# A change to a kernel

A Trainium2 kernel in Tile. Each change is traced through the code before it is run; then its result is given, and at the end why.

## The reference

~~~python
import jax, jax.numpy as jnp
from jax import lax
import numpy as np
D_MODEL = 1024
BATCH = 1
SEQ = 4096
DEPTH = 1
DEC_BATCH = 8
DEC_SEQ = 16
PAST_LEN = 1024
CHUNK = 64
MIX_WIDTH = D_MODEL
POOL_WINDOWS = (2, 4, 8, 16)
POOL_GROUP_DIM = D_MODEL // 16
POOL_WIDTH = len(POOL_WINDOWS) * POOL_GROUP_DIM
POOL_HIST = max(POOL_WINDOWS) - 1
CONV_WIDTH = 3 * D_MODEL // 8
CONV_K = 3
CONV_HIST = CONV_K - 1
GMLP_WIDTH = 3 * D_MODEL // 8
GMLP_HEADS = 6
GMLP_HEAD_DIM = GMLP_WIDTH // GMLP_HEADS
GMLP_CHUNK = 128
SPLIT_SIZES = (POOL_WIDTH, POOL_WIDTH,
               CONV_WIDTH, CONV_WIDTH, CONV_WIDTH, CONV_WIDTH,
               GMLP_WIDTH, GMLP_WIDTH, GMLP_WIDTH)
PROJ_WIDTH = sum(SPLIT_SIZES)
EPS = 1e-6
kernel_name = "hybrid_pool_conv_gmlp_stream_step"
def rmsnorm(x, g):
    x32 = x.astype(jnp.float32)
    y = x32 * lax.rsqrt(jnp.mean(x32 * x32, axis=-1, keepdims=True) + EPS)
    return (y * g.astype(jnp.float32)).astype(x.dtype)
def layernorm(x, g, b):
    x32 = x.astype(jnp.float32)
    mu = jnp.mean(x32, axis=-1, keepdims=True)
    var = jnp.mean(jnp.square(x32 - mu), axis=-1, keepdims=True)
    y = (x32 - mu) * lax.rsqrt(var + EPS)
    return (y * g.astype(jnp.float32) + b.astype(jnp.float32)).astype(x.dtype)
def pool_mix(p, hist, pos0, w_pool, pool_scale):
    L = p.shape[1]
    full = jnp.concatenate([hist, p], axis=1)
    cs = jnp.cumsum(full.astype(jnp.float32), axis=1)
    cs = jnp.pad(cs, ((0, 0), (1, 0), (0, 0)))
    pos = pos0 + jnp.arange(L, dtype=jnp.int32)
    outs = []
    for g, w in enumerate(POOL_WINDOWS):
        sl = slice(g * POOL_GROUP_DIM, (g + 1) * POOL_GROUP_DIM)
        wsum = cs[:, POOL_HIST + 1:, sl] - cs[:, POOL_HIST + 1 - w:POOL_HIST + 1 - w + L, sl]
        cnt = jnp.minimum(pos + 1, w).astype(jnp.float32)
        d = (wsum / cnt[None, :, None]).astype(p.dtype) - p[..., sl]
        outs.append(jnp.einsum('bld,de->ble', d, w_pool[g]))
    out = jnp.concatenate(outs, axis=-1) * pool_scale
    return out, full[:, -POOL_HIST:]
def conv_mix(q, hist, w_conv):
    L = q.shape[1]
    full = jnp.concatenate([hist, q], axis=1)
    out = sum(w_conv[k] * full[:, k:k + L] for k in range(CONV_K))
    return out, full[:, -CONV_HIST:]
def gmlp_mix(u, v, w_s, b_s):
    B, L, _ = v.shape
    n = min(L, GMLP_CHUNK)
    blk = jnp.arange(n) // CHUNK
    mask = blk[None, :] <= blk[:, None]
    w = jnp.where(mask[None], w_s[:, :n, :n], 0)
    vh = v.reshape(B, L // n, n, GMLP_HEADS, GMLP_HEAD_DIM)
    mixed = jnp.einsum('hts,bcshd->bcthd', w, vh) + b_s[:, :n].T[None, None, :, :, None]
    return u * mixed.reshape(B, L, GMLP_WIDTH)
def layer(x, c, pool_hist, conv_hist, pos0, norm_g, w_ada, b_ada, w_in, w_pool, pool_scale,
          w_conv, v_norm_g, v_norm_b, w_s, b_s, w_out):
    mod = jax.nn.silu(c) @ w_ada + b_ada
    shift, scale, gate = jnp.split(mod, 3, axis=-1)
    h = rmsnorm(x, norm_g) * (1 + scale[:, None]) + shift[:, None]
    z = h @ w_in
    p, z_pool, gb, gc, hx, z_conv, u, v, z_gmlp = jnp.split(
        z, list(np.cumsum(SPLIT_SIZES)[:-1]), axis=-1)
    y_pool, new_pool = pool_mix(p, pool_hist, pos0, w_pool, pool_scale)
    y_conv, new_conv = conv_mix(gc * hx, conv_hist, w_conv)
    vn = layernorm(v, v_norm_g, v_norm_b)
    y_gmlp = gmlp_mix(u, vn, w_s, b_s)
    y = jnp.concatenate([y_pool * jax.nn.silu(z_pool),
                         gb * y_conv * jax.nn.silu(z_conv),
                         y_gmlp * jax.nn.silu(z_gmlp)], axis=-1) @ w_out
    return x + gate[:, None] * y, new_pool, new_conv, vn
def setup_inputs(seed: int = 0) -> dict:
    key = jax.random.key(seed)
    ks = jax.random.split(key, 20)
    nrm = lambda k, s, sc: jax.random.normal(k, s, jnp.float32) * sc
    D = D_MODEL
    return {
        "x_prompt": nrm(ks[0], (BATCH, SEQ, D), 1.0),
        "x_sample": nrm(ks[1], (DEC_BATCH, DEC_SEQ, D), 1.0),
        "state_pool": nrm(ks[2], (DEPTH, DEC_BATCH, POOL_HIST, POOL_WIDTH), 1.0),
        "state_conv": nrm(ks[3], (DEPTH, DEC_BATCH, CONV_HIST, CONV_WIDTH), 1.0),
        "c_prompt": nrm(ks[4], (BATCH, D), 1.0),
        "c_sample": nrm(ks[5], (DEC_BATCH, D), 1.0),
        "norm_g": 1.0 + nrm(ks[6], (DEPTH, D), 0.05),
        "w_ada": nrm(ks[7], (DEPTH, D, 3 * D), 0.5 * D ** -0.5),
        "b_ada": nrm(ks[8], (DEPTH, 3 * D), 0.02),
        "w_in": nrm(ks[9], (DEPTH, D, PROJ_WIDTH), D ** -0.5),
        "w_pool": nrm(ks[10], (DEPTH, len(POOL_WINDOWS), POOL_GROUP_DIM, POOL_GROUP_DIM), POOL_GROUP_DIM ** -0.5),
        "pool_scale": 1.0 + nrm(ks[11], (DEPTH, POOL_WIDTH), 0.1),
        "w_conv": nrm(ks[12], (DEPTH, CONV_K, CONV_WIDTH), CONV_K ** -0.5),
        "v_norm_g": 1.0 + nrm(ks[13], (DEPTH, GMLP_WIDTH), 0.05),
        "v_norm_b": nrm(ks[14], (DEPTH, GMLP_WIDTH), 0.02),
        "w_s": nrm(ks[15], (DEPTH, GMLP_HEADS, GMLP_CHUNK, GMLP_CHUNK), GMLP_CHUNK ** -0.5),
        "b_s": 1.0 + nrm(ks[16], (DEPTH, GMLP_HEADS, GMLP_CHUNK), 0.1),
        "w_out": nrm(ks[17], (DEPTH, MIX_WIDTH, D), MIX_WIDTH ** -0.5),
        "final_norm_g": 1.0 + nrm(ks[18], (D,), 0.05),
    }
def reference(x_prompt, x_sample, state_pool, state_conv, c_prompt, c_sample, norm_g, w_ada, b_ada,
              w_in, w_pool, pool_scale, w_conv, v_norm_g, v_norm_b, w_s, b_s, w_out, final_norm_g):
    xp, xs = x_prompt, x_sample
    zero_pool = jnp.zeros((xp.shape[0], POOL_HIST, POOL_WIDTH), xp.dtype)
    zero_conv = jnp.zeros((xp.shape[0], CONV_HIST, CONV_WIDTH), xp.dtype)
    pool_p, conv_p, pool_s, conv_s, v_s = [], [], [], [], []
    for l in range(DEPTH):
        params = (norm_g[l], w_ada[l], b_ada[l], w_in[l], w_pool[l], pool_scale[l], w_conv[l],
                  v_norm_g[l], v_norm_b[l], w_s[l], b_s[l], w_out[l])
        xp, npool, nconv, _ = layer(xp, c_prompt, zero_pool, zero_conv, 0, *params)
        pool_p.append(npool)
        conv_p.append(nconv)
        xs, npool, nconv, vrows = layer(xs, c_sample, state_pool[l], state_conv[l], PAST_LEN, *params)
        pool_s.append(npool)
        conv_s.append(nconv)
        v_s.append(vrows)
    y_prompt = rmsnorm(xp, final_norm_g)
    y_sample = rmsnorm(xs, final_norm_g)
    return (y_prompt, y_sample, jnp.stack(pool_p), jnp.stack(conv_p), jnp.stack(pool_s),
            jnp.stack(conv_s), jnp.stack(v_s))
_drawn_inputs = setup_inputs
def setup_inputs(seed=0):
    import zlib
    import numpy as np
    out = dict(_drawn_inputs(seed))
    spreads = {}
    factors = {'state_pool': 3.742, 'pool_scale': 6.36, 'v_norm_b': 2.963, 'b_s': 4.077}
    for name, (base, spread) in spreads.items():
        noise = np.random.default_rng([zlib.crc32(name.encode()), seed]).standard_normal(out[name].shape)
        drawn = base * np.exp(spread * noise) if base else spread * noise
        out[name] = __import__('jax').numpy.asarray(drawn.astype(out[name].dtype))
    for name, factor in factors.items():
        out[name] = (out[name] * factor).astype(out[name].dtype)
    return out
~~~

## The kernel

This version passes the check below.

~~~python
from contextlib import ExitStack
import numpy as np
import concourse.bass as bass
import concourse.tile as tile
from concourse import bass_isa, mybir
from concourse._compat import with_exitstack
from concourse.masks import make_identity
F32 = mybir.dt.float32
F16 = mybir.dt.float16
BF16 = mybir.dt.bfloat16
I32 = mybir.dt.int32
AF = mybir.ActivationFunctionType
ALU = mybir.AluOpType
AX = mybir.AxisListType
RED = bass_isa.ReduceOp
P = 128
D = 1024
KT = D // P
SEQ = 4096
NB = 8
ND = 16
TB = 2
BT = TB * P
NPB = SEQ // BT
EPS = 1e-6
WINDOWS = (2, 4, 8, 16)
HIST = 15
MAGIC = 0x5F3759DF
PARTS = ((0, 0), (0, 1), (1, 0))
COLS = dict(p=0, zp=256, gb=512, gc=896, hx=1280, zc=1664, u=2048, v=2432, zg=2816)
class Blk:
    def __init__(self, i):
        self.i = i
        self.dec = i == NPB
        self.n = P if self.dec else BT
        self.tt = self.n // P
        self.last = i == NPB - 1
@with_exitstack
def trunk_kernel(ctx, tc, x, xs, xT, xsT, cT, wada, bada, badag, ng, win, wout, wpool, pscale, wconv,
                 lng, lnb, lngr, lnbr, wsT, wsS, bsr, bsS, fg, stp, stc, csel, cexp, ccnt, cinv,
                 y, ys, npp, ncp, nps, ncs, nvs):
    nc = tc.nc
    gsd = nc.dram_tensor("gate_s", (P, D), F32, kind="Internal").ap()
    pool = lambda name, bufs, **kw: ctx.enter_context(tc.tile_pool(name=name, bufs=bufs, **kw))
    wts = pool("wts", 1)
    con = pool("con", 1)
    hlp = pool("hlp", 2)
    yfp = pool("yfp", 1)
    xp = pool("xp", 4)
    tp = pool("tp", 2)
    sm = pool("sm", 3)
    psp = pool("psp", 8, space=bass.MemoryType.PSUM)
    def psum(name):
        return psp.tile([P, 512], F32, tag="ps", name=name)
    def pow2(m, inv, s):
        a = sm.tile([P, 1], F32, tag="p2a", name="p2a")
        nc.vector.tensor_scalar(a, m, 1e-30, None, ALU.max)
        b = sm.tile([P, 1], I32, tag="p2b", name="p2b")
        nc.vector.tensor_scalar(b, a.bitcast(I32), 0x7F800000, None, ALU.bitwise_and)
        nc.vector.tensor_scalar(inv, b.bitcast(F32), 2.0 ** -14, None, ALU.mult)
        nc.vector.reciprocal(s, inv)
    def rsqrt(v, n):
        def new(name):
            return temp(name, n) if n > 8 else sm.tile([P, n], F32, tag=name, name=name)
        t = new("rs_t").bitcast(I32)
        nc.vector.tensor_scalar(t, v.bitcast(I32), 1, None, ALU.logical_shift_right)
        r = new("rs_r")
        nc.vector.tensor_scalar(r.bitcast(I32), t, -1, MAGIC, ALU.mult, ALU.add)
        for _ in range(3):
            q = new("rs_q")
            nc.vector.tensor_tensor(q, r, r, ALU.mult)
            nc.vector.tensor_tensor(q, q, v, ALU.mult)
            nc.vector.tensor_scalar(q, q, -0.5, 1.5, ALU.mult, ALU.add)
            r2 = new("rs_r")
            nc.vector.tensor_tensor(r2, r, q, ALU.mult)
            r = r2
        return r
    def allmax(m, name):
        o = sm.tile([P, 1], F32, tag="am_" + name, name="am_" + name)
        nc.gpsimd.partition_all_reduce(o, m, P, RED.max)
        return o
    def split(dst_hi, dst_lo, src, s, pool=False):
        if pool:
            nc.gpsimd.tensor_scalar(dst_hi, src, s, 1.0, ALU.mult, ALU.mult)
        else:
            nc.scalar.activation(dst_hi, src, AF.Identity, scale=s)
        nc.vector.scalar_tensor_tensor(dst_lo, src, s, dst_hi, ALU.mult, ALU.subtract)
    def bound(out, src, junk):
        nc.scalar.activation(junk.bitcast(BF16), src, AF.Abs, accum_out=out)
    def absmax(out, src, axis=AX.X):
        nc.vector.tensor_reduce(out, src, axis, ALU.max, apply_absolute_value=True)
    def temp(name, n, dtype=F32):
        return tp.tile([P, BT], dtype, tag="tt", name=name, bufs=9)[:, :n]
    def wide(name):
        return tp.tile([P, 2 * BT], F32, tag="xk", name=name, bufs=3)
    def seg(ap, f=ND):
        return ap.rearrange("p (s f) -> p s f", f=f)
    ident = con.tile([P, P], F32, name="ident")
    make_identity(nc, ident)
    def load(ap, shape, name):
        t = con.tile(shape, F32, name=name)
        nc.sync.dma_start(t, ap)
        return t
    c_sb = load(cT, [P, KT, 32], "c_sb")
    sel = load(csel, [P, NB + 1], "sel")
    ba = load(bada, [P, 24], "ba")
    g_in = load(ng, [P, KT], "g_in")
    def xrows(k, t):
        return xs if k.dec else x[(k.i * TB + t) * P:(k.i * TB + t + 1) * P, :]
    def load_stats(k):
        ss = sm.tile([P, k.tt], F32, tag="ss", name="ss")
        for t in range(k.tt):
            xt = xp.tile([P, D], F32, tag="x", name="xt")
            nc.sync.dma_start(xt, xrows(k, t))
            nc.scalar.activation(xt, xt, AF.Square, accum_out=ss[:, t:t + 1])
        v = sm.tile([P, k.tt], F32, tag="msq", name="msq")
        nc.vector.tensor_scalar(v, ss, 1.0 / D, EPS, ALU.mult, ALU.add)
        return rsqrt(v, k.tt)
    blocks = [Blk(i) for i in range(NPB + 1)]
    order = [(g, j) for j in range(2) for g in ("gc", "hx", "gb", "zc")] + [("v", 0), ("p", 0), ("p", 1)]
    order += [(g, 2) for g in ("gc", "hx", "gb", "zc")] + [("zp", 0), ("zp", 1)]
    order += [(g, j) for j in range(3) for g in ("u", "zg")]
    width = lambda f: 3 if f[0] == "v" else 1
    slot = {f: sum(map(width, order[:i])) for i, f in enumerate(order)}
    NW, AHEAD = 25, 8
    wall = wts.tile([P, NW + 8, 2 * KT * P], F16, name="wall")
    def parts(at, n):
        return wall[:, at:at + n, :].rearrange("p n c -> p (n c)").rearrange("p (a k c) -> p a k c", a=2, k=KT)
    def raw(at, n=1):
        return wall[:, at:at + n, :].rearrange("p n c -> p (n c)").bitcast(F32).rearrange("p (k c) -> p k c", k=KT)
    def w_load(f):
        for i in range(width(f)):
            nc.sync.dma_start(raw(slot[f] + i + AHEAD), win[COLS[f[0]] // P + f[1] + i])
    nc.scalar.activation(c_sb, c_sb, AF.Silu)
    nc.vector.tensor_scalar(ba[:, 8:16], ba[:, 8:16], 1.0, None, ALU.add)
    def ada_load(ch):
        st = raw(NW + 4 * (ch % 2), 4)
        for q in range(2):
            nc.sync.dma_start(st[:, 4 * q:4 * q + 4, :], wada[ch, :, 4 * q:4 * q + 4, :])
        return st
    def ada_chunk(st):
        ps = psum("ps_ada")
        for k in range(KT):
            j = 32 * (k % 4)
            nc.tensor.matmul(ps[j:j + 32, :], c_sb[:, k, :], st[:, k, :], start=k < 4, stop=k >= 4,
                             tile_position=(0, j))
        t = wide("t_ada")
        nc.scalar.copy(t, ps)
        return t
    Am = con.tile([P, KT, NB + 1], F32, name="Am")
    Bm = con.tile([P, KT, NB + 1], F32, name="Bm")
    ih = con.tile([P, 1], F32, name="ih")
    sh = con.tile([P, 1], F32, name="sh")
    def hprep(b, r):
        n = b.n
        ps = psum("ps_r")
        for t in range(b.tt):
            nc.tensor.transpose(ps[:, t * P:(t + 1) * P], r[:, t:t + 1].broadcast_to([P, P]), ident)
        h = hlp.tile([P, 2, KT, BT], F16, tag="hl", name="h")
        for k2 in range(KT // 2):
            xk = wide("xk")[:, :2 * n].rearrange("p (a b) -> p a b", a=2)
            nc.sync.dma_start(xk, xsT[:, 2 * k2:2 * k2 + 2, :] if b.dec else xT[b.i, :, 2 * k2:2 * k2 + 2, :])
            for e in range(2):
                k = 2 * k2 + e
                t = temp("ht", n)
                hi, lo = h[:, 0, k, :n], h[:, 1, k, :n]
                if not b.dec:
                    A, B = Am[:, k, NB:NB + 1], Bm[:, k, NB:NB + 1]
                    nc.vector.scalar_tensor_tensor(t, xk[:, e, :], A, ps[:, :n], ALU.mult, ALU.mult)
                    nc.scalar.activation(hi, t, AF.Identity, bias=B)
                    nc.vector.scalar_tensor_tensor(lo, t, B, hi, ALU.add, ALU.subtract)
                else:
                    sh3 = [P, NB, ND]
                    A = Am[:, k, 0:NB].unsqueeze(2).broadcast_to(sh3)
                    B = Bm[:, k, 0:NB].unsqueeze(2).broadcast_to(sh3)
                    nc.vector.tensor_tensor(seg(t), seg(xk[:, e, :]), A, ALU.mult)
                    nc.vector.tensor_tensor(t, t, ps[:, :n], ALU.mult)
                    nc.vector.tensor_tensor(seg(t), seg(t), B, ALU.add)
                    nc.scalar.copy(hi, t)
                    nc.vector.tensor_tensor(lo, t, hi, ALU.subtract)
        return h
    def normalise0(x0):
        ones = wide("ones")[:, :P]
        nc.vector.memset(ones, 1.0)
        ps = psum("ps_r")[:, :BT]
        for q in range(2):
            sq = xp.tile([P, 4, BT], F32, tag="x", name="sq")
            nc.scalar.activation(sq, x0[:, 4 * q:4 * q + 4, :], AF.Square)
            for k in range(4):
                nc.tensor.matmul(ps, ones, sq[:, k, :], start=q == 0 and k == 0, stop=q == 1 and k == 3)
        v = temp("msq", BT)
        nc.vector.tensor_scalar(v, ps, 1.0 / D, EPS, ALU.mult, ALU.add)
        r = rsqrt(v, BT)
        nc.vector.tensor_tensor(x0, x0, r.unsqueeze(1).broadcast_to([P, KT, BT]), ALU.mult)
    def hprep0(x0):
        h = hlp.tile([P, 2, KT, BT], F16, tag="hl", name="h")
        for k in range(KT):
            t = x0[:, k, :]
            nc.vector.tensor_scalar(t, t, Am[:, k, NB:NB + 1], Bm[:, k, NB:NB + 1], ALU.mult, ALU.add)
            nc.scalar.copy(h[:, 0, k, :], t)
            (nc.gpsimd if k % 2 else nc.vector).tensor_tensor(h[:, 1, k, :], t, h[:, 0, k, :], ALU.subtract)
        return h
    w_hl, w_inv = {}, {}
    def prep_w(f):
        n = width(f)
        m = sm.tile([P, 3], F32, tag="wm", name="wm")
        w = parts(slot[f], n)
        sts = []
        for i in range(n):
            st = raw(slot[f] + i + AHEAD)
            cols = slice(i * P, (i + 1) * P)
            bound(m[:, i:i + 1], st, w[:, 0, :, cols])
            sts.append((st, cols))
        m1 = m[:, 0:1]
        if n > 1:
            m1 = sm.tile([P, 1], F32, tag="wm1", name="wm1")
            nc.vector.tensor_reduce(m1, m[:, 0:n], AX.X, ALU.max)
        inv = con.tile([P, 1], F32, name=f"winv_{f[0]}{f[1]}")
        s = sm.tile([P, 1], F32, tag="ws", name="ws")
        pow2(allmax(m1, "w"), inv, s)
        for i, (st, cols) in enumerate(sts):
            split(w[:, 0, :, cols], w[:, 1, :, cols], st, s, pool=(slot[f] + i) % 4 > 0)
        w_hl[f], w_inv[f] = w, inv
    def prep_next():
        if len(w_hl) < len(order):
            prep_w(order[len(w_hl)])
    def small_weights():
        g = {}
        g["wpool"] = load(wpool, [P, 2, P], "wpool_sb")
        g["pscale"] = load(pscale, [P, 2], "pscale_sb")
        g["wconv"] = load(wconv, [P, 3, 3], "wconv_sb")
        g["stc"] = load(stc, [P, 3, NB, 2], "stc_sb")
        g["cinv"] = load(cinv, [P, 2], "cinv_sb")
        g["ccnt"] = load(ccnt, [P, 2, ND], "ccnt_sb")
        lg = load(lng, [P, 6], "lng_sb")
        lb = load(lnb, [P, 6], "lnb_sb")
        g["qh"] = con.tile([P, 3, 2], F32, name="qh")
        g["ph"] = con.tile([P, 2, HIST], F32, name="ph")
        nc.vector.memset(g["qh"], 0.0)
        nc.vector.memset(g["ph"], 0.0)
        g["lg"], g["lb"] = lg, lb
        return g
    def mixer(g, dec):
        st = xp.tile([P, 6, P], F32, tag="x", name="st_ws")
        nc.sync.dma_start(st, wsS if dec else wsT)
        if not dec:
            nc.vector.memset(st[64:128, :, 0:64], 0.0)
        m = sm.tile([P, 1], F32, tag="wsm", name="wsm")
        absmax(m, st, AX.XY)
        inv = sm.tile([P, 1], F32, tag="wsi", name="wsi")
        s = sm.tile([P, 1], F32, tag="wss", name="wss")
        pow2(allmax(m, "ws"), inv, s)
        w = con.tile([P, 2, 6, P], F16, tag="ws", name="ws")
        split(w[:, 0], w[:, 1], st, s)
        gc = con.tile([P, 6], F32, tag="wsg", name="wsg")
        nc.vector.tensor_scalar(gc, g["lg"], inv, 2.0 ** -10, ALU.mult, ALU.mult)
        bias = con.tile([P, 6, P], F32, tag="wsb", name="wsb")
        nc.sync.dma_start(bias, (bsS if dec else bsr).broadcast_to([P, 6, P]))
        ones = wide("ones")[:, :P]
        nc.vector.memset(ones, 1.0)
        for i in range(2):
            ps = psum("ps_rs")
            nc.tensor.matmul(ps[:, 0:384], ones, st[:, 3 * i:3 * i + 3, :], start=True, stop=True)
            for j in range(3):
                e = 3 * i + j
                nc.vector.scalar_tensor_tensor(bias[:, e, :], ps[:, j * P:(j + 1) * P], g["lb"][:, e:e + 1],
                                               bias[:, e, :], ALU.mult, ALU.add)
        return w, gc, bias
    def gates(hf, st, g):
        t = ada_chunk(st)
        hs = slice(hf * 512, hf * 512 + 512)
        ex = wide("ex")[:, :2 * P].rearrange("p (a b) -> p a b", a=2)
        nc.sync.dma_start(ex, cexp)
        for i in range(2):
            gt = g["gp"][:, hs] if i == 0 else wide("gate_s")
            nc.sync.dma_start(gt, badag[:, hs].broadcast_to([P, 512]))
            ps = psum("ps_gate")
            nc.tensor.matmul(ps, ex[:, i, :], t, start=True, stop=True)
            nc.vector.tensor_tensor(gt, ps, gt, ALU.add)
            if i:
                nc.scalar.dma_start(gsd[:, hs], gt)
    def out_weights(hf, g):
        m = sm.tile([P, 4], F32, tag="wom", name="wom")
        w = parts(NW + 4 * hf, 4)
        sts = []
        for q in range(4):
            st = xp.tile([P, 2, 512], F32, tag="x", name="st_wo")
            nc.sync.dma_start(st, wout[hf, :, 2 * q:2 * q + 2, :])
            bound(m[:, q:q + 1], st, w[:, 0, 2 * q:2 * q + 2, :])
            sts.append(st)
        m1 = sm.tile([P, 1], F32, tag="wm1", name="wm1")
        nc.vector.tensor_reduce(m1, m, AX.X, ALU.max)
        inv = con.tile([P, 1], F32, name=f"woinv{hf}")
        s = sm.tile([P, 1], F32, tag="ws", name="ws")
        pow2(allmax(m1, "w"), inv, s)
        for q in range(4):
            split(w[:, 0, 2 * q:2 * q + 2, :], w[:, 1, 2 * q:2 * q + 2, :], sts[q], s)
        g["w"].append(w)
        g["inv"].append(inv)
    def use(b, f):
        if b.i == 0:
            while len(w_hl) < min(order.index(f) + 3, len(order)):
                prep_next()
            nc.vector.tensor_tensor(w_inv[f], w_inv[f], ih, ALU.mult)
        return w_hl[f]
    def proj(b, f, h):
        n = b.n
        w = use(b, f)
        ps = psum(f"z_{f[0]}")[:, :n]
        i = 0
        for k in range(KT):
            for a, c in PARTS:
                nc.tensor.matmul(ps, w[:, a, k, :], h[:, c, k, :n], start=i == 0, stop=i == 3 * KT - 1)
                i += 1
        return ps
    state = {}
    def finish(k, a, s, ya, ym):
        n = a.shape[1]
        nc.vector.tensor_tensor(ya[:, k, :n], a, s, ALU.mult)
        absmax(ym[:, k:k + 1], ya[:, k, :n])
    def conv_tile(b, j, h, ya, ym):
        G = state["G"]
        n = b.n
        wc = G["wconv"]
        ps = proj(b, ("gc", j), h)
        gc = temp("gc", n)
        nc.scalar.activation(gc, ps, AF.Identity, scale=w_inv[("gc", j)])
        ps = proj(b, ("hx", j), h)
        ci = w_inv[("hx", j)]
        q = tp.tile([P, BT + 2], F32, tag="q", name="q", bufs=2)
        c = temp("c", n)
        if not b.dec:
            q, cv, gv, pv = q[:, :n + 2], c, gc, ps
            at = lambda i: q[:, i:i + n]
            hist = q[:, 0:2]
            nc.gpsimd.tensor_copy(hist, G["qh"][:, j, :])
        else:
            q = q[:, :NB * (ND + 2)].rearrange("p (s f) -> p s f", f=ND + 2)
            cv, gv, pv = seg(c), seg(gc), seg(ps)
            at = lambda i: q[:, :, i:i + ND]
            nc.gpsimd.tensor_copy(q[:, :, 0:2], G["stc"][:, j])
        nc.vector.scalar_tensor_tensor(at(2), pv, ci, gv, ALU.mult, ALU.mult)
        if b.dec:
            nc.scalar.dma_start(ncs[:, j], q[:, :, ND:])
        else:
            nc.gpsimd.tensor_copy(G["qh"][:, j, :], q[:, n:n + 2])
        nc.scalar.activation(cv, at(2), AF.Identity, scale=wc[:, j, 2:3])
        for i in (1, 0):
            nc.vector.scalar_tensor_tensor(cv, at(i), wc[:, j, i:i + 1], cv, ALU.mult, ALU.add)
        ps = proj(b, ("gb", j), h)
        nc.vector.scalar_tensor_tensor(c, ps, w_inv[("gb", j)], c, ALU.mult, ALU.mult)
        ps = proj(b, ("zc", j), h)
        s = temp("sz", n)
        nc.scalar.activation(s, ps, AF.Silu, scale=w_inv[("zc", j)])
        finish(2 + j, c, s, ya, ym)
    def pool_in(b, i, h):
        G = state["G"]
        n = b.n
        ps = proj(b, ("p", i), h)
        wi = w_inv[("p", i)]
        d = temp("d", n)
        def ext(name):
            t = tp.tile([P, BT + 16], F32, tag="pw", name=name, bufs=5)
            return t[:, :n + 16] if not b.dec else t[:, :NB * 32].rearrange("p (s f) -> p s f", f=32)
        pe = ext("pe")
        cut = (lambda t, a, z=None: t[:, a:z]) if not b.dec else (lambda t, a, z=None: t[:, :, a:z])
        if not b.dec:
            nc.gpsimd.tensor_copy(pe[:, 1:16], G["ph"][:, i, :])
            nc.scalar.activation(pe[:, 16:], ps, AF.Identity, scale=wi)
            nc.gpsimd.tensor_copy(G["ph"][:, i, :], pe[:, n + 1:])
            dv = d
        else:
            nc.sync.dma_start(pe[:, :, 1:16], stp[:, i])
            nc.scalar.activation(pe[:, :, 16:], seg(ps), AF.Identity, scale=wi)
            nc.scalar.dma_start(nps[:, i], pe[:, :, 17:])
            dv = seg(d)
        depth = (2, 4)[i]
        sums, lo = [pe], 1
        for e in range(depth):
            w = 1 << e
            lo += w
            s = ext("pw")
            nc.gpsimd.tensor_tensor(cut(s, lo), cut(sums[-1], lo), cut(sums[-1], lo - w, -w), ALU.add)
            sums.append(s)
        for e, rows in ((depth - 1, slice(0, 64)), (depth, slice(64, 128))):
            s = sums[e]
            nc.vector.scalar_tensor_tensor(dv[rows], cut(s, 16)[rows], G["cinv"][rows, i:i + 1],
                                           cut(pe, 16)[rows], ALU.mult, ALU.subtract)
            if b.i == 0:
                f = sm.tile([P, ND], F32, tag="cf", name="cf")
                nc.vector.tensor_tensor(f[rows], s[rows, 16:32], G["ccnt"][rows, i, :], ALU.mult)
                nc.vector.tensor_tensor(d[rows, 0:ND], f[rows], pe[rows, 16:32], ALU.subtract)
        return d
    def pool_out(b, i, d, h, ya, ym):
        G = state["G"]
        n = b.n
        psd = psum("ps_pl")[:, :n]
        nc.tensor.matmul(psd, G["wpool"][:, i, :], d, start=True, stop=True)
        ps = proj(b, ("zp", i), h)
        s = temp("sz", n)
        nc.scalar.activation(s, ps, AF.Silu, scale=w_inv[("zp", i)])
        nc.vector.scalar_tensor_tensor(ya[:, i, :n], psd, G["pscale"][:, i:i + 1], s, ALU.mult, ALU.mult)
        absmax(ym[:, i:i + 1], ya[:, i, :n])
    def gmlp_v(b, h):
        f = ("v", 0)
        w, c = use(b, f), w_inv[f]
        vh = tp.tile([P, 2, 6, b.tt, 64], F16, tag="vh", name="vh", bufs=1)
        st = sm.tile([P, TB, 6], F32, tag="bst", name="bst")
        mv = sm.tile([P, TB, 2], F32, tag="bmv", name="bmv")
        pss = []
        for t in range(b.tt):
            ps = psum("z_v")[:, :384]
            i = 0
            for k in range(KT):
                for a, e in PARTS:
                    nc.tensor.matmul(ps, h[:, a, k, t * P:(t + 1) * P], w[:, e, k, :], start=i == 0, stop=i == 3 * KT - 1)
                    i += 1
            nc.vector.bn_stats(st[:, t, :], ps)
            nc.vector.bn_aggr(mv[:, t, :], st[:, t, :])
            pss.append(ps)
        tt = b.tt
        var = sm.tile([P, tt], F32, tag="var", name="var")
        nc.vector.tensor_scalar(var, mv[:, :tt, 1], c, c, ALU.mult, ALU.mult)
        nc.vector.tensor_scalar(var, var, EPS, None, ALU.add)
        r = rsqrt(var, tt)
        a = sm.tile([P, tt], F32, tag="va", name="va")
        nb = sm.tile([P, tt], F32, tag="vb", name="vb")
        nc.vector.tensor_scalar(a, r, c, 2.0 ** 10, ALU.mult, ALU.mult)
        nc.vector.tensor_tensor(nb, mv[:, :tt, 0], a, ALU.mult)
        nc.vector.tensor_scalar(nb, nb, -1.0, None, ALU.mult)
        for t in range(tt):
            v = tp.tile([P, 384], F32, tag="v32", name="v32", bufs=2)
            nc.vector.tensor_scalar(v, pss[t], a[:, t:t + 1], nb[:, t:t + 1], ALU.mult, ALU.add)
            v3 = seg(v, 64)
            nc.scalar.copy(vh[:, 0, :, t, :], v3)
            nc.vector.tensor_tensor(vh[:, 1, :, t, :], v3, vh[:, 0, :, t, :], ALU.subtract)
            if b.dec:
                gb = xp.tile([P, 2, 384], F32, tag="x", name="gb_ln")
                nc.sync.dma_start(gb[:, 0, :], lngr.broadcast_to([P, 384]))
                nc.sync.dma_start(gb[:, 1, :], lnbr.broadcast_to([P, 384]))
                vn = tp.tile([P, 384], F32, tag="v32", name="vn", bufs=2)
                nc.vector.scalar_tensor_tensor(vn, v, 2.0 ** -10, gb[:, 0, :], ALU.mult, ALU.mult)
                nc.vector.tensor_tensor(vn, vn, gb[:, 1, :], ALU.add)
                nc.scalar.dma_start(nvs, vn)
        return vh
    def gmlp_mix(b, i, vh):
        G = state["G"]
        ps = psum("ps_mix")
        m = temp("mix", b.n)
        w, gc, bias = G["mixer"]
        for e in range(2):
            hd = 2 * i + e
            o = ps[:, e * P:(e + 1) * P]
            for n, (a, c) in enumerate(PARTS):
                st = vh[:, a, hd, :, :] if not b.dec else vh[:, a, 2 * i:2 * i + 2, 0, :]
                nc.tensor.matmul(o, st, w[:, c, hd, :], start=n == 0, stop=n == 2)
            to = slice(64 * e, 64 * e + 64)
            for t in range(b.tt):
                of = to if b.dec else slice(64 * t, 64 * t + 64)
                nc.vector.scalar_tensor_tensor(m[to, t * P:(t + 1) * P], o[of], gc[of, hd:hd + 1],
                                               bias[of, hd, :], ALU.mult, ALU.add)
        return m
    def gmlp_out(b, i, m, h, ya, ym):
        n = b.n
        ps = proj(b, ("u", i), h)
        nc.vector.scalar_tensor_tensor(m, ps, w_inv[("u", i)], m, ALU.mult, ALU.mult)
        ps = proj(b, ("zg", i), h)
        s = temp("sz", n)
        nc.scalar.activation(s, ps, AF.Silu, scale=w_inv[("zg", i)])
        finish(5 + i, m, s, ya, ym)
    def in_block(b, h):
        ya = yfp.tile([P, KT, BT], F32, tag="y", name="ya")
        ym = sm.tile([P, KT], F32, tag="ym", name="ym")
        if b.i == 0:
            state["G"] = small_weights()
            state["O"] = O = {"w": [], "inv": [], "gp": con.tile([P, D], F32, name="gate_p")}
            O["fg"] = con.tile([P, D], F32, name="fgain")
        conv_tile(b, 0, h, ya, ym)
        conv_tile(b, 1, h, ya, ym)
        if b.i == 1:
            gates(0, ada_st.pop(0), state["O"])
            out_weights(0, state["O"])
        vh = gmlp_v(b, h)
        if b.i == 0:
            state["G"]["mixer"] = mixer(state["G"], False)
        if b.dec:
            state["G"]["mixer"] = mixer(state["G"], True)
        ds = [pool_in(b, i, h) for i in range(2)]
        conv_tile(b, 2, h, ya, ym)
        if b.i == 1:
            gates(1, ada_st.pop(0), state["O"])
            out_weights(1, state["O"])
        for i in range(2):
            pool_out(b, i, ds[i], h, ya, ym)
        if b.i == 0:
            nc.sync.dma_start(O["fg"], fg.broadcast_to([P, D]))
            state["h"] = hprep(blocks[1], load_stats(blocks[1]))
        for i in range(3):
            m = gmlp_mix(b, i, vh)
            gmlp_out(b, i, m, h, ya, ym)
        if b.last:
            nc.scalar.dma_start(npp, state["G"]["ph"])
            nc.scalar.dma_start(ncp, state["G"]["qh"])
        m1 = sm.tile([P, 1], F32, tag="ym1", name="ym1")
        nc.vector.tensor_reduce(m1, ym, AX.X, ALU.max)
        iy = sm.tile([P, 1], F32, tag="iy", name="iy")
        sy = sm.tile([P, 1], F32, tag="sy", name="sy")
        pow2(allmax(m1, "y"), iy, sy)
        return ya, iy, sy
    def split_y(b, ya, sy):
        yh = hlp.tile([P, 2, KT, BT], F16, tag="hl", name="yh")
        for k in range(KT):
            split(yh[:, 0, k, :b.n], yh[:, 1, k, :b.n], ya[:, k, :b.n], sy)
        return yh
    def out_block(b, yh, iy):
        O = state["O"]
        io = sm.tile([P, 2], F32, tag="io", name="io")
        for hf in range(2):
            nc.vector.tensor_tensor(io[:, hf:hf + 1], iy, O["inv"][hf], ALU.mult)
        gate = O["gp"]
        if b.dec:
            gate = xp.tile([P, D], F32, tag="x", name="gate_s")
            nc.sync.dma_start(gate, gsd)
        for t in range(b.tt):
            xt = xp.tile([P, D], F32, tag="x", name="xr")
            nc.sync.dma_start(xt, xrows(b, t))
            for hf in range(2):
                ps = psum("ps_o")
                w = O["w"][hf]
                i = 0
                for k in range(KT):
                    for a, c in PARTS:
                        nc.tensor.matmul(ps, yh[:, a, k, t * P:(t + 1) * P], w[:, c, k, :], start=i == 0, stop=i == 3 * KT - 1)
                        i += 1
                hs = slice(hf * 512, hf * 512 + 512)
                nc.vector.scalar_tensor_tensor(ps, ps, io[:, hf:hf + 1], gate[:, hs], ALU.mult, ALU.mult)
                nc.vector.tensor_tensor(xt[:, hs], ps, xt[:, hs], ALU.add)
            ss = sm.tile([P, 1], F32, tag="oss", name="oss")
            junk = wide("junk")
            nc.scalar.activation(junk.bitcast(BF16), xt, AF.Square, accum_out=ss)
            v = sm.tile([P, 1], F32, tag="omsq", name="omsq")
            nc.vector.tensor_scalar(v, ss, 1.0 / D, EPS, ALU.mult, ALU.add)
            r = rsqrt(v, 1)
            nc.vector.scalar_tensor_tensor(xt, xt, r, O["fg"], ALU.mult, ALU.mult)
            nc.scalar.dma_start(ys if b.dec else y[(b.i * TB + t) * P:(b.i * TB + t + 1) * P, :], xt)
    chunks = (2, 3, 0, 1)
    ada_st = [ada_load(2)]
    x0 = yfp.tile([P, KT, BT], F32, tag="y", name="x0")
    nc.sync.dma_start(x0, xT[0])
    ada_st += [ada_load(3)]
    normalise0(x0)
    for n, ch in enumerate(chunks):
        t = ada_chunk(ada_st.pop(0))
        if n < 2:
            w_load(order[n])
            ada_st.append(ada_load(chunks[n + 2]))
            prep_next()
        ps = psum("ps_mod")
        pv = ps[:, 0:64].rearrange("p (a b) -> p a b", a=4)[:, :, 0:NB + 1]
        for i in range(4):
            nc.tensor.matmul(pv[:, i, :], t[:, i * P:(i + 1) * P], sel, start=True, stop=True)
        half = ch % 2
        bias = ba[:, ch * 4:ch * 4 + 4].unsqueeze(2).broadcast_to([P, 4, NB + 1])
        dst = (Am if ch >= 2 else Bm)[:, half * 4:half * 4 + 4, :]
        nc.vector.tensor_tensor(dst, pv, bias, ALU.add)
        if ch >= 2:
            gv = g_in[:, half * 4:half * 4 + 4].unsqueeze(2).broadcast_to([P, 4, NB + 1])
            nc.vector.tensor_tensor(dst, dst, gv, ALU.mult)
    for f in order[2:]:
        w_load(f)
    bd = wide("bd")[:, :2 * KT * (NB + 1)].rearrange("p (a b c) -> p a b c", a=2, b=KT)
    for e, M in enumerate((Am, Bm)):
        nc.vector.scalar_tensor_tensor(bd[:, e], M, -1.0, M, ALU.mult, ALU.max)
    nc.vector.scalar_tensor_tensor(bd[:, 0], bd[:, 0], 32.0, bd[:, 1], ALU.mult, ALU.add)
    hm = sm.tile([P, 1], F32, tag="hm", name="hm")
    nc.vector.tensor_reduce(hm, bd[:, 0], AX.XY, ALU.max)
    pow2(allmax(hm, "h"), ih, sh)
    nc.vector.tensor_scalar(Am, Am, sh, None, ALU.mult)
    nc.vector.tensor_scalar(Bm, Bm, sh, None, ALU.mult)
    h = hprep0(x0)
    prev = None
    for b in blocks:
        ya, iy, sy = in_block(b, h)
        if b.i == 0:
            h = state["h"]
            ada_st += [ada_load(4), ada_load(5)]
        elif not b.dec:
            nb = blocks[b.i + 1]
            h = hprep(nb, load_stats(nb))
        if prev is not None:
            out_block(*prev)
        yh = split_y(b, ya, sy)
        prev = (b, yh, iy)
    out_block(*prev)
def kernel(x_prompt, x_sample, state_pool, state_conv, c_prompt, c_sample, norm_g, w_ada, b_ada,
           w_in, w_pool, pool_scale, w_conv, v_norm_g, v_norm_b, w_s, b_s, w_out, final_norm_g):
    import concourse.bacc as _bacc
    import concourse.tile as _tile
    from concourse import mybir as _mybir
    from concourse.bass_utils import run_bass_kernel_spmd as _run
    f = np.asarray
    cont = np.ascontiguousarray
    xp, xs = f(x_prompt)[0], f(x_sample).reshape(NB * ND, D)
    cc = np.concatenate([f(c_sample), f(c_prompt), np.zeros((32 - NB - 1, D), np.float32)], axis=0)
    col = lambda a, n: cont(f(a).reshape(n, P).T)
    ws = f(w_s)[0]
    wsS = np.zeros((P, 6, P), np.float32)
    for s in range(NB):
        sl = slice(s * ND, s * ND + ND)
        wsS[sl, :, sl] = ws[:, :ND, :ND].transpose(2, 0, 1)
    wp = f(w_pool)[0]
    wpb = np.zeros((P, 2, P), np.float32)
    for gi in range(4):
        sl = slice((gi % 2) * 64, (gi % 2) * 64 + 64)
        wpb[sl, gi // 2, sl] = wp[gi]
    bs = f(b_s)[0]
    twice = lambda a: cont(np.concatenate([f(a).reshape(6, 64).T] * 2, axis=0))
    csel = np.zeros((P, NB + 1), np.float32)
    cexp = np.zeros((P, 2, P), np.float32)
    for j in range(4):
        csel[32 * j + np.arange(NB + 1), np.arange(NB + 1)] = 1.0
        cexp[32 * j + NB, 0, :] = 1.0
        cexp[32 * j + np.arange(P) // ND, 1, np.arange(P)] = 1.0
    win_of = np.array([[WINDOWS[2 * i + p // 64] for i in range(2)] for p in range(P)])
    cinv = (1.0 / win_of).astype(np.float32)
    ccnt = (1.0 / np.minimum(np.arange(ND)[None, None, :] + 1, win_of[:, :, None])).astype(np.float32)
    ins = dict(
        x=xp, xs=xs,
        xT=cont(xp.reshape(NPB, BT, KT, P).transpose(0, 3, 2, 1)),
        xsT=cont(xs.reshape(P, KT, P).transpose(2, 1, 0)),
        cT=cont(cc.reshape(32, KT, P).transpose(2, 1, 0)),
        wada=cont(f(w_ada)[0].reshape(KT, P, 6, 512).transpose(2, 1, 0, 3)),
        bada=col(b_ada, 24),
        badag=f(b_ada)[:, 2 * D:],
        ng=col(norm_g, KT),
        win=cont(f(w_in)[0].reshape(KT, P, 25, P).transpose(2, 1, 0, 3)),
        wout=cont(f(w_out)[0].reshape(KT, P, 2, 512).transpose(2, 1, 0, 3)),
        wpool=wpb,
        pscale=col(pool_scale, 2),
        wconv=cont(f(w_conv)[0].reshape(3, 3, P).transpose(2, 1, 0)),
        lng=twice(v_norm_g),
        lnb=twice(v_norm_b),
        lngr=f(v_norm_g),
        lnbr=f(v_norm_b),
        wsT=cont(ws.transpose(2, 0, 1)),
        wsS=wsS,
        bsr=bs.reshape(1, 6, P),
        bsS=np.tile(bs[:, :ND], (1, NB)).reshape(1, 6, P),
        fg=f(final_norm_g).reshape(1, D),
        stp=cont(f(state_pool)[0].reshape(NB, HIST, 2, P).transpose(3, 2, 0, 1)),
        stc=cont(f(state_conv)[0].reshape(NB, 2, 3, P).transpose(3, 2, 0, 1)),
        csel=csel, cexp=cexp, ccnt=ccnt, cinv=cinv,
    )
    outs = dict(y=(SEQ, D), ys=(P, D), npp=(P, 2, HIST), ncp=(P, 3, 2), nps=(P, 2, NB, HIST),
                ncs=(P, 3, NB, 2), nvs=(P, 384))
    nc = _bacc.Bacc("TRN2", target_bir_lowering=False, num_devices=1, dynamic_dma_scratch_size=1024)
    arrays, args = {}, []
    for name, a in ins.items():
        a = cont(a)
        arrays[f"in_{name}"] = a
        args.append(nc.dram_tensor(f"in_{name}", a.shape, _mybir.dt.from_np(a.dtype), kind="ExternalInput").ap())
    for name, shape in outs.items():
        args.append(nc.dram_tensor(f"out_{name}", shape, F32, kind="ExternalOutput").ap())
    with _tile.TileContext(nc) as tc:
        trunk_kernel(tc, *args)
    r = _run(nc, [arrays], core_ids=[0])
    got = {name: r.results[0][f"out_{name}"] for name in outs}
    y_prompt = got["y"][None]
    y_sample = got["ys"].reshape(NB, ND, D)
    npool_p = got["npp"].transpose(2, 1, 0).reshape(1, 1, HIST, 256)
    nconv_p = got["ncp"].transpose(2, 1, 0).reshape(1, 1, 2, 384)
    npool_s = got["nps"].transpose(2, 3, 1, 0).reshape(1, NB, HIST, 256)
    nconv_s = got["ncs"].transpose(2, 3, 1, 0).reshape(1, NB, 2, 384)
    nv_s = got["nvs"].reshape(1, NB, ND, 384)
    return tuple(cont(a) for a in (y_prompt, y_sample, npool_p, nconv_p, npool_s, nconv_s, nv_s))
~~~

## The check

Each version is built for the chip and then run in the instruction-level simulator with its race detector on. The run must end, and the outputs must be finite and agree with the reference within bounds. A version can fail by a data race, a semaphore race, a deadlock, NaN or inf, wrong values, a read of memory that it has not written, or a refusal by the build. The simulator fills memory that was never written with NaN and refuses most reads of bytes that still belong to an earlier tile. Tile gives a tile its slot at its first write; tiles of one tag take their slots in the order in which the code first writes them, while other ready work may be reordered; a deadlock over slots is found when the kernel is built.

## Change 1, to the kernel above

~~~diff
--- before.py
+++ after.py
@@ -53,9 +53,10 @@
     def psum(name):
         return psp.tile([P, 512], F32, tag="ps", name=name)
     def pow2(m, inv, s):
-        a = sm.tile([P, 1], F32, tag="p2a", name="p2a")
+        n = m.shape[1]
+        a = sm.tile([P, 4], F32, tag="p2a", name="p2a")[:, :n]
         nc.vector.tensor_scalar(a, m, 1e-30, None, ALU.max)
-        b = sm.tile([P, 1], I32, tag="p2b", name="p2b")
+        b = sm.tile([P, 4], I32, tag="p2b", name="p2b")[:, :n]
         nc.vector.tensor_scalar(b, a.bitcast(I32), 0x7F800000, None, ALU.bitwise_and)
         nc.vector.tensor_scalar(inv, b.bitcast(F32), 2.0 ** -14, None, ALU.mult)
         nc.vector.reciprocal(s, inv)
@@ -76,7 +77,7 @@
             r = r2
         return r
     def allmax(m, name):
-        o = sm.tile([P, 1], F32, tag="am_" + name, name="am_" + name)
+        o = sm.tile([P, 4], F32, tag="am_" + name, name="am_" + name)[:, :m.shape[1]]
         nc.gpsimd.partition_all_reduce(o, m, P, RED.max)
         return o
     def split(dst_hi, dst_lo, src, s, pool=False):
@@ -97,14 +98,14 @@
         return ap.rearrange("p (s f) -> p s f", f=f)
     ident = con.tile([P, P], F32, name="ident")
     make_identity(nc, ident)
-    def load(ap, shape, name):
+    def load(ap, shape, name, queue=None):
         t = con.tile(shape, F32, name=name)
-        nc.sync.dma_start(t, ap)
+        (queue or nc.sync).dma_start(t, ap)
         return t
-    c_sb = load(cT, [P, KT, 32], "c_sb")
-    sel = load(csel, [P, NB + 1], "sel")
-    ba = load(bada, [P, 24], "ba")
-    g_in = load(ng, [P, KT], "g_in")
+    c_sb = load(cT, [P, KT, 32], "c_sb", nc.scalar)
+    sel = load(csel, [P, NB + 1], "sel", nc.scalar)
+    ba = load(bada, [P, 24], "ba", nc.scalar)
+    g_in = load(ng, [P, KT], "g_in", nc.scalar)
     def xrows(k, t):
         return xs if k.dec else x[(k.i * TB + t) * P:(k.i * TB + t + 1) * P, :]
     def load_stats(k):
@@ -123,6 +124,7 @@
     width = lambda f: 3 if f[0] == "v" else 1
     slot = {f: sum(map(width, order[:i])) for i, f in enumerate(order)}
     NW, AHEAD = 25, 8
+    LA, SC = 4, 4
     wall = wts.tile([P, NW + 8, 2 * KT * P], F16, name="wall")
     def parts(at, n):
         return wall[:, at:at + n, :].rearrange("p n c -> p (n c)").rearrange("p (a k c) -> p a k c", a=2, k=KT)
@@ -201,29 +203,38 @@
             (nc.gpsimd if k % 2 else nc.vector).tensor_tensor(h[:, 1, k, :], t, h[:, 0, k, :], ALU.subtract)
         return h
     w_hl, w_inv = {}, {}
-    def prep_w(f):
-        n = width(f)
-        m = sm.tile([P, 3], F32, tag="wm", name="wm")
-        w = parts(slot[f], n)
-        sts = []
-        for i in range(n):
-            st = raw(slot[f] + i + AHEAD)
-            cols = slice(i * P, (i + 1) * P)
-            bound(m[:, i:i + 1], st, w[:, 0, :, cols])
-            sts.append((st, cols))
-        m1 = m[:, 0:1]
-        if n > 1:
+    groups = [order[0:2], order[2:4], order[4:8], order[8:9], order[9:13], order[13:17], order[17:21], order[21:23]]
+    scaled = {}
+    def scale_group():
+        fs = groups[len(scaled)]
+        n = len(fs)
+        m = sm.tile([P, 4], F32, tag="wm", name="wm")
+        for i, f in enumerate(fs):
+            for e in range(width(f)):
+                bound(m[:, i + e:i + e + 1], raw(slot[f] + e + AHEAD), parts(slot[f], width(f))[:, 0, :, e * P:(e + 1) * P])
+        if fs[0][0] == "v":
             m1 = sm.tile([P, 1], F32, tag="wm1", name="wm1")
-            nc.vector.tensor_reduce(m1, m[:, 0:n], AX.X, ALU.max)
-        inv = con.tile([P, 1], F32, name=f"winv_{f[0]}{f[1]}")
-        s = sm.tile([P, 1], F32, tag="ws", name="ws")
-        pow2(allmax(m1, "w"), inv, s)
-        for i, (st, cols) in enumerate(sts):
-            split(w[:, 0, :, cols], w[:, 1, :, cols], st, s, pool=(slot[f] + i) % 4 > 0)
-        w_hl[f], w_inv[f] = w, inv
-    def prep_next():
-        if len(w_hl) < len(order):
-            prep_w(order[len(w_hl)])
+            nc.vector.tensor_reduce(m1, m[:, 0:3], AX.X, ALU.max)
+            m = m1
+        inv = con.tile([P, n], F32, name=f"winv{len(scaled)}")
+        s = con.tile([P, n], F32, name=f"wsc{len(scaled)}")
+        pow2(allmax(m[:, 0:n], "w"), inv, s)
+        scaled[len(scaled)] = (fs, inv, s)
+    def split_next():
+        f = order[len(w_hl)]
+        fs, inv, s = next(g for g in scaled.values() if f in g[0])
+        i = fs.index(f)
+        w = parts(slot[f], width(f))
+        for e in range(width(f)):
+            cols = slice(e * P, (e + 1) * P)
+            split(w[:, 0, :, cols], w[:, 1, :, cols], raw(slot[f] + e + AHEAD), s[:, i:i + 1],
+                  pool=(slot[f] + e) % 4 > 0)
+        w_hl[f], w_inv[f] = w, inv[:, i:i + 1]
+    def prep_to(n):
+        while len(w_hl) < min(n, len(order)):
+            while sum(len(g[0]) for g in scaled.values()) < min(len(w_hl) + 1 + SC, len(order)):
+                scale_group()
+            split_next()
     def small_weights():
         g = {}
         g["wpool"] = load(wpool, [P, 2, P], "wpool_sb")
@@ -299,9 +310,10 @@
         g["inv"].append(inv)
     def use(b, f):
         if b.i == 0:
-            while len(w_hl) < min(order.index(f) + 3, len(order)):
-                prep_next()
-            nc.vector.tensor_tensor(w_inv[f], w_inv[f], ih, ALU.mult)
+            prep_to(order.index(f) + 1 + LA)
+            for fs, inv, _ in scaled.values():
+                if fs[0] == f:
+                    nc.vector.tensor_scalar(inv, inv, ih, None, ALU.mult)
         return w_hl[f]
     def proj(b, f, h):
         n = b.n
@@ -552,9 +564,7 @@
     for n, ch in enumerate(chunks):
         t = ada_chunk(ada_st.pop(0))
         if n < 2:
-            w_load(order[n])
             ada_st.append(ada_load(chunks[n + 2]))
-            prep_next()
         ps = psum("ps_mod")
         pv = ps[:, 0:64].rearrange("p (a b) -> p a b", a=4)[:, :, 0:NB + 1]
         for i in range(4):
@@ -566,8 +576,9 @@
         if ch >= 2:
             gv = g_in[:, half * 4:half * 4 + 4].unsqueeze(2).broadcast_to([P, 4, NB + 1])
             nc.vector.tensor_tensor(dst, dst, gv, ALU.mult)
-    for f in order[2:]:
+    for f in order:
         w_load(f)
+    prep_to(2)
     bd = wide("bd")[:, :2 * KT * (NB + 1)].rearrange("p (a b c) -> p a b c", a=2, b=KT)
     for e, M in enumerate((Am, Bm)):
         nc.vector.scalar_tensor_tensor(bd[:, e], M, -1.0, M, ALU.mult, ALU.max)
~~~

### Trace

1. Hunks in order.
- `pow2`: tiles `p2a`, `p2b` in `sm` become [P,4], sliced to `m.shape[1]`.
- `allmax`: its `am_*` tile becomes [P,4], sliced likewise.
- `load`: optional queue. `c_sb`, `sel`, `ba`, `g_in` move to `nc.scalar`.
- `LA, SC = 4, 4`: look-ahead constants.
- `prep_w`/`prep_next` become `scale_group`, `split_next`, `prep_to`. They touch `wall`, `wm`, `wm1`, and new `con` tiles `winv0..7`, `wsc0..7`.
- `use`: calls `prep_to(index + 5)`. The `ih` multiply is done once per group.
- Chunk loop: `w_load` and `prep_next` are removed. After it, all of `order` is loaded and `prep_to(2)` runs.

2. `pow2` and `allmax`. Do any callers pass something that is not two-dimensional? The callers pass `m1`, `m`, `hm` as [P,1], or `m[:, 0:n]`. In `mixer`, `m` is [P,1], so n = 1. For group 0, n = 2: the bounds fill `m[:, 0:2]` and only `m[:, 0:2]` is read, so columns 2 and 3 stay unread. `inv` and `s` are [P,n], matching `a` and `b`. The bitcast keeps a 4-byte element. The reduction on GpSimd uses SBUF only. This closes.

3. The load queue. The Trainium skill's DMA page says DMAs issued from SP and ACT are both HWDGE and run on the same 16 engines, so plain loads are legal there. The tiles and names are unchanged, and Tile supplies the waits to the Silu and to the `ba` add. This closes.

4. Removal of the early loads. Who fills the raw slots before the first bound? `for f in order: w_load(f)` stands before `prep_to(2)`. Raw data for weight slot s goes to wall slot s+8, so the range is 8 to 32. Slots 25–32 also hold ada chunks. `ada_load(0)` and `ada_load(1)` are consumed by `ada_chunk` inside the loop, which precedes the loads in the code. Each slot is written before it is read, so this closes.

5. The `ih` multiply. Is each group scaled exactly once, before a use of any member? Block 0 uses gc0, hx0, gb0, zc0, then the j=1 set, v, p0, p1, the j=2 set, zp0, zp1, then u/zg pairs. That is `order` itself. The first member of each group is therefore used first, and `if fs[0] == f` scales all n columns of `inv` at that moment. `w_inv[f]` is a view `inv[:, i:i + 1]`, so it sees the product. `ih` is produced by `pow2(allmax(hm, "h"), ih, sh)` before the blocks run. For block 1 and later, `b.i == 0` is false. This closes.

6. Slots. Indices 0–7 hold slots 0–7, v (index 8) holds 8–10, and p0 and p1 (9, 10) hold 11 and 12. gc2, hx2, gb2, zc2 (11–14) hold 13–16; zp0 and zp1 (15, 16) hold 17 and 18; the six u/zg (17–22) hold 19–24. One slot is 2·8·128 F16 = 4096 bytes, equal to 8·128 F32, so a raw weight fills exactly one slot.

The aliasing is therefore: wall slot s first carries the raw data of weight slot s−8, then the split halves of weight slot s. A write into `parts(slot[f])` is safe only after weight slot s−8 has been split.

7. Which operations write `parts`? `split_next` writes both halves. `scale_group` also writes them: `bound(m[...], raw(slot[f] + e + AHEAD), parts(...)[:, 0, :, ...])` runs `nc.scalar.activation(junk.bitcast(BF16), src, AF.Abs, accum_out=out)`, and the junk lands in the hi half of slot s. In the previous text, this bound came directly before the same weight's split. Now it may run up to a group plus `SC` weights earlier. Does s−8 always come first?

8. Running `prep_to` by hand, with w = `len(w_hl)` and T = the number scaled.
- w=0: T must reach 5. Groups 0, 1, 2 run, so T=8. Junk goes to slots 0–7, where no raw data lives. Safe.
- w=1, 2, 3: 6, 7, 8 needed; no group runs.
- w=4: 9 needed. Group 3 (v) runs, T=9. Its junk goes into the hi half of the three-slot region, 6144 bytes: slot 8 and half of slot 9. Those held raw weights 0 and 1, both split. Safe.
- w=5: 10 needed. Group 4 runs, `order[9:13]` = p0, p1, gc2, hx2, in slots 11, 12, 13, 14. These hold the raw data of weight slots 3, 4, 5, 6. With w=5 only indices 0–4 have been split. Slots 5 (hx1) and 6 (gb1) have not.

9. Does anything protect the raw hx1 and gb1? In `prep_to` the inner `while` calls `scale_group()` before `split_next()`, so the bounds on gc2 and hx2 precede hx1's split in the code. Tile orders overlapping accesses of one tile in traced order, so it enforces that order. The junk for gc2 covers the first 2048 bytes of slot 13, which is k = 0..3 of raw hx1. The junk for hx2 does the same to raw gb1 in slot 14. `split(..., raw(slot[f] + e + AHEAD), ...)` for indices 5 and 6 then reads pairs of bf16 absolute values as fp32. No reload follows, since every `w_load` was issued once.

10. Is w=5 actually reached in that state? Use of gc0 calls `prep_to(5)`, ending at w=5. Use of hx0 calls `prep_to(6)`, whose first trip has w=5 and T=9. It is certain on every schedule.

11. What kind of failure? The bytes are written and belong to the one `wall` tile, so neither NaN memory nor a stale tile is read. A bf16 pair seen as fp32 is close to the positive bf16 in the upper half, of the size of a gc2 or hx2 weight. The scale came from true hx1 and gb1 maxima, putting those below 2^15. The weights share one distribution, so F16 overflow is not expected. The numbers stay finite. Half of the contraction for conv channels 128–255 uses wrong weights, so `ncp`, `ncs`, `y` and `ys` are far off.

12. Remaining groups. w=9: group 5, slots 15–18, over raw slots 7–10, all split. w=13: group 6, slots 19–22, over raw 11–14, split. w=17: group 7, slots 23 and 24, over raw 15 and 16, split. These close. `sm` tiles rotate with short lives, and the `con` growth is a few dozen bytes, so no slot cycle or space fault appears.

13. Weighing: the one fault is certain. The junk output of the group 4 bounds destroys raw hx1 and gb1 before their split. The accesses are ordered and the bytes finite, so the forecast is a build and a run that end, with wrong values in the conv state and both y outputs.

Verdict before the run: it gives wrong values (chance of passing: 3 in 100).

### Result

The version gave wrong values.

~~~text
output 0 (1, 4096, 1024): relative error 8.114e-02 (under 2e-2 is asked for); farthest at (0, 608, 426): -1.1386220455169678 for 0.9471916556358337
output 1 (8, 16, 1024): relative error 7.154e-02 (under 2e-2 is asked for); farthest at (4, 10, 600): -2.7278807163238525 for -1.5165174007415771
output 2 (1, 1, 15, 256): relative error 5.494e-07 (under 2e-2 is asked for); farthest at (0, 0, 10, 135): -2.302574872970581 for -2.30257248878479
output 3 (1, 1, 2, 384): relative error 6.023e-01 (under 2e-2 is asked for); farthest at (0, 0, 0, 150): -1.3881357908248901 for 3.9470651149749756
output 4 (1, 8, 15, 256): relative error 5.359e-07 (under 2e-2 is asked for); farthest at (0, 0, 14, 185): -2.401709794998169 for -2.4017140865325928
output 5 (1, 8, 2, 384): relative error 5.547e-01 (under 2e-2 is asked for); farthest at (0, 3, 0, 185): -0.7838200330734253 for 6.601897716522217
output 6 (1, 8, 16, 384): relative error 5.070e-07 (under 2e-2 is asked for); farthest at (0, 1, 13, 179): 2.1735520362854004 for 2.173548936843872
~~~

## Trying a fix

Steps 8 to 10 found it: the gc2 and hx2 bounds overwrite raw hx1 and gb1. Outputs 3 and 5 (6.023e-01, 5.547e-01) are farthest at channels 150 and 185, inside 128–255; outputs 0 and 1 inherit 8.114e-02 and 7.154e-02. The repair must bound gc2 and hx2 after both splits.

~~~diff
--- before.py
+++ after.py
@@ -204,5 +204,5 @@
         return h
     w_hl, w_inv = {}, {}
-    groups = [order[0:2], order[2:4], order[4:8], order[8:9], order[9:13], order[13:17], order[17:21], order[21:23]]
+    groups = [order[0:2], order[2:4], order[4:8], order[8:9], order[9:11], order[11:13], order[13:17], order[17:21], order[21:23]]
     scaled = {}
     def scale_group():
~~~

At w=5 only p0 and p1 are bounded, over slots 11 and 12, whose raw weights 3 and 4 are split. T becomes 11, so gc2 and hx2 wait until w=7, after raw 5 and 6 are split. T is then 13 again, and later groups keep their safe places. The cost is two small con tiles, still fewer than the original 23 winv tiles. First members still come first in use order, and outputs 2, 4 and 6 already agree, so little risk remains. Chance of passing: 95 in 100.

The patched version passed the check.

The pass confirms that the patch cures the fault: gc2 and hx2 are now bounded once raw hx1 and gb1 are split. It was not run on a chip. Given up are two trips of their look-ahead and one shared scale group of four. "The repair must bound gc2 and hx2 after both splits" is too strong: sending the junk to scratch would also do.

## Why change 1 failed

The rule comes from the code: wall slot s holds the raw weight of slot s−8 until `split_next` has read it, so the junk of `bound` may go there only afterwards. In the kernel before the change, `prep_w` bounded and split one weight before the next, so raw s−8 was already consumed. A chip would be harmed too, since the ordered instructions themselves destroy the data.

The trace in hindsight. The forecast was right, and by the true cause. Steps 8 and 9 decided it, and the recount of slots and groups agrees; the patched version changes only the grouping there, and passes.

Step 11 is false in "The scale came from true hx1 and gb1 maxima": `bound` uses `accum_out`, which adds the absolute values, so the scale comes from the largest per-partition sum of 1024 absolute weights. That leaves more headroom below F16 overflow, so the finite forecast stands. Step 12 is false in "the `con` growth is a few dozen bytes": 16 `winv` and `wsc` tiles take the place of 23 `winv` tiles, and with each padded to 32 bytes a partition `con` shrinks, so no space fault follows either way.

The result settles step 11's doubt about overflow: the printed outputs are finite. No run showed a second fault.

To carry over. When a look-ahead moves one stage of a pipeline earlier, list every write of that stage, discarded outputs included, and check at each trip that the bytes beneath hold no input still awaiting a later stage.
